# A change to a kernel

A Trainium2 kernel in raw Bass. Each change is traced through the code before it is run; then its result is given, and at the end why.

## The inputs

From the reference program:

~~~python
D_MODEL = 1024
BATCH = 1
SEQ = 2048
DEPTH = 1
DEC_BATCH = 1
DEC_SEQ = 64
PAST_LEN = 512
CHUNK = 64
Q_BLOCK = 128
MIX_WIDTH = D_MODEL
GLA_WIDTH = MIX_WIDTH // 2
GLA_HEADS = 4
GLA_DV = GLA_WIDTH // GLA_HEADS
GLA_DK = GLA_DV // 2
GLA_KEY = GLA_HEADS * GLA_DK
GATE_RANK = 16
GATE_NORM = 16.0
SB_WIDTH = MIX_WIDTH - GLA_WIDTH
SB_HEADS = 8
SB_HD = SB_WIDTH // SB_HEADS
D_FF = 4 * D_MODEL
EPS = 1e-6
SPLITS = (GLA_KEY, GLA_KEY, GLA_WIDTH, GLA_WIDTH, GATE_RANK, SB_WIDTH, SB_WIDTH, SB_WIDTH)
IN_COLS = sum(SPLITS)
SPLIT_IDX = [int(i) for i in np.cumsum(SPLITS)[:-1]]
kernel_name = 'gla_stickbreaking_hybrid_stream_step'
_drawn_inputs = setup_inputs
def setup_inputs(seed: int = 0) -> dict:
    key = jax.random.key(seed)
    ks = jax.random.split(key, 20)
    f32 = jnp.float32
    nrm = lambda k, s, sc: jax.random.normal(k, s, f32) * sc
    return {
        'x_prompt': nrm(ks[0], (BATCH, SEQ, D_MODEL), 1.0),
        'x_sample': nrm(ks[1], (DEC_BATCH, DEC_SEQ, D_MODEL), 1.0),
        'cache_sb_k': nrm(ks[2], (DEPTH, DEC_BATCH, PAST_LEN, SB_HEADS, SB_HD), 1.0),
        'cache_sb_v': nrm(ks[3], (DEPTH, DEC_BATCH, PAST_LEN, SB_HEADS, SB_HD), 1.0),
        'state_gla': nrm(ks[4], (DEPTH, DEC_BATCH, GLA_HEADS, GLA_DK, GLA_DV), 0.5),
        'norm1_g': 1.0 + nrm(ks[5], (DEPTH, D_MODEL), 0.02),
        'w_in': nrm(ks[6], (DEPTH, D_MODEL, IN_COLS), D_MODEL ** -0.5),
        'w_a2': nrm(ks[7], (DEPTH, GATE_RANK, GLA_KEY), GATE_RANK ** -0.5),
        'b_a2': nrm(ks[8], (DEPTH, GLA_KEY), 0.1),
        'q_norm_g': 1.0 + nrm(ks[9], (DEPTH, SB_HD), 0.02),
        'k_norm_g': 1.0 + nrm(ks[10], (DEPTH, SB_HD), 0.02),
        'gla_norm_g': 1.0 + nrm(ks[11], (DEPTH, GLA_DV), 0.02),
        'w_out': nrm(ks[12], (DEPTH, MIX_WIDTH, D_MODEL), MIX_WIDTH ** -0.5),
        'norm2_g': 1.0 + nrm(ks[13], (DEPTH, D_MODEL), 0.02),
        'w_up': nrm(ks[14], (DEPTH, D_MODEL, D_FF), D_MODEL ** -0.5),
        'w_down': nrm(ks[15], (DEPTH, D_FF, D_MODEL), D_FF ** -0.5),
    }
def setup_inputs(seed=0):
    import zlib
    import numpy as np
    out = dict(_drawn_inputs(seed))
    spreads = {}
    factors = {'q_norm_g': 52.858, 'gla_norm_g': 6.638, 'norm2_g': 3.265}
    for name, (base, spread) in spreads.items():
        noise = np.random.default_rng([zlib.crc32(name.encode()), seed]).standard_normal(out[name].shape)
        drawn = base * np.exp(spread * noise) if base else spread * noise
        out[name] = __import__('jax').numpy.asarray(drawn.astype(out[name].dtype))
    for name, factor in factors.items():
        out[name] = (out[name] * factor).astype(out[name].dtype)
    return out
~~~

## The kernel

This version passes the check below. Parts that the changes do not touch are left out, as marked.

~~~python
from collections import namedtuple
from contextlib import ExitStack
import concourse.bass as bass
from concourse import mybir
F32 = mybir.dt.float32
F32R = mybir.dt.float32r
ALU = mybir.AluOpType
ACT = mybir.ActivationFunctionType
AX = mybir.AxisListType
P = 128
D = 1024
KC = D // P
SEQ, DEC, PAST = 2048, 64, 512
TILES = SEQ // P + 1
ROWS = TILES * P
KEYS = SEQ + PAST + P
NEW_KEY_COL = SEQ + PAST
GLA_HEADS, DK, DV = 4, 64, 128
SB_HEADS, HD = 8, 64
RANK = 16
GATE_NORM = 16.0
D_FF = 4 * D
EPS = 1e-6
NEG = -(2.0 ** 100)
CHUNK = 64
LEVELS = (32, 16, 8, 4, 2, 1)
C_GQK, C_GV, C_GATE, C_ALR, C_SQ, C_SK, C_SV = 0, 512, 1024, 1536, 1552, 2064, 2576
G_QK, G_V, G_GATE, SB_Q, SB_K, SB_V = range(6)
GROUP_COLS = (C_GQK, C_GV, C_GATE, C_SQ, C_SK, C_SV)
NG = len(GROUP_COLS)
FULL_BLOCKS = 3
BT = 4
LAST_BT = TILES - FULL_BLOCKS * BT
NB = FULL_BLOCKS + 1
NTS = [BT] * FULL_BLOCKS + [LAST_BT]
ROWS_BEFORE = [sum(NTS[:b]) for b in range(NB + 1)]
NC = PAST // P
PAIRS = KC // 2
W_RING = 5
# ... lines 40 to 43 left out
DCOLS = (NL + 1) * P
SCOLS = NL * CHUNK + P
Use = namedtuple("Use", "at key by")
class Pool:
    def __init__(self, nc, tag):
        self.nc, self.tag, self.ctx, self.semaphores = nc, tag, ExitStack(), []
# ... lines 50 to 55 left out
            self.nc.all_engine_barrier()
        return done
    def sb(self, name, shape, dt=F32):
# ... lines 59 to 64 stand in the diff
    def sems(self, name, n):
        return [self.sem(f"{name}{i}") for i in range(n)]
    def block(self):
        return self.ctx.enter_context(self.nc.Block())
def raw(ap):
    return ap.bitcast(F32)
# ... lines 71 to 76 left out
class Streams:
    def __init__(self, *streams):
        self.streams = [[next(s), s] for s in streams]
    def to(self, pos):
# ... lines 81 to 89 left out
class Ring:
    def __init__(self, banks, uses):
        self.banks, self.uses = banks, sorted(uses)
        self.index = {u.key: k for k, u in enumerate(self.uses)}
        self.counts = {by: [sum(u.by == by for u in self.uses[:k + 1]) for k in range(len(self.uses))] for by in "AD"}
    def full(self, *key):
# ... lines 96 to 106 left out
class Front:
    def __init__(self):
        self.slots = [(b, g, j) for b in range(NB) for g in range(NG) for j in range(NTS[b])]
        self.number = {s: n for n, s in enumerate(self.slots)}
        self.end_all = len(self.slots) * SLOT
        self.items = [("c", t) for t in range(NC)] + [s for s in self.slots if s[1] in (SB_Q, SB_K)]
        self.item = {s: c for c, s in enumerate(self.items)}
        kept = [s for s in self.slots if s[1] not in (SB_Q, SB_K)]
        self.kept = {s: q for q, s in enumerate(kept)}
        by = {G_GATE: "D", SB_Q: "D", SB_K: "D", SB_V: "D"}
        self.pj = Ring(4, [Use(self.start(*s), s, by.get(s[1], "A")) for s in self.slots])
        tt = []
        for b in range(NB):
            for j in range(NTS[b]):
                if b == 0:
                    at = (-4.5e3, 3e3, 8.4e3, 13.8e3)[j]
                elif j < 3:
                    at = self.end(b - 1, SB_V, j + 1) + 20
                else:
                    at = self.end(b, 0, j - 3) + 20
                tt += [Use(at + a, ("x", b, j, a), "D") for a in range(2)]
                tt.append(Use(self.end(b, G_V, j) + 40, ("la", b, j, 0), "D"))
            for a in range(2):
                tt.append(Use(self.end(b, 0, 2 + a) + 60, ("alr", b, 0, a), "D"))
        for s in self.items:
            tt.append(Use(self.item_at(s) + 11000, ("t", self.item[s], 0, 0), "D"))
        self.tt = Ring(2, tt)
        self.p0, self.T = [], []
        first = [self.start(b, G_GATE, 1) for b in range(NB)] + [self.end_all]
        for b in range(NB):
            for j in range(NTS[b]):
                T = (first[b + 1] - first[b]) / NTS[b]
                self.p0.append(first[b] + j * T)
                self.T.append(T)
        order = (("pt", 0.0, "A"), ("pd00", 0.06, "A"), ("pd01", 0.06, "A"), ("pd10", 0.16, "A"), ("pd11", 0.16, "A"),
                 ("sc0", 0.38, "D"), ("sc1", 0.38, "D"), ("pu0", 0.50, "D"), ("pu1", 0.50, "D"),
                 ("sc2", 0.66, "D"), ("sc3", 0.66, "D"), ("po0", 0.92, "A"), ("po1", 0.92, "A"))
        self.gp = Ring(2, [Use(self.gla(t, x) + k, (name, t), by) for t in range(TILES) for k, (name, x, by) in enumerate(order)])
# ... lines 145 to 162 left out
def phase_front(nc, x, cache_k, cache_v, norm_g, w_in, w_a2, b_a2, qg, kg, ident, gla_g, state_in, sum_mats, end_mat, score_mask,
                qT, kT, vS, new_k, new_v, gqk, gv, sgate, la, mix, new_state):
    plan = Front()
    tiles = [(b, j) for b in range(NB) for j in range(NTS[b])]
    NW = NB * NG * PAIRS
    with Pool(nc, "fr") as m:
# ... lines 169 to 175 left out
        xh = m.sb("xh", [P, KC, LAST_BT * P], F32R)
        xl = m.sb("xl", [P, KC, LAST_BT * P], F32R)
# ... lines 178 to 221 left out
        tt = m.ps("tt", [P, 2, 512])
        gp = m.ps("gp", [P, 2, 512])
        s_c, s_cg, s_cl, s_cs = m.sem("consts"), m.sem("consts_gain"), m.sem("consts_gla"), m.sem("consts_set")
        s_x, s_sq, s_r1, s_rx, s_xn, s_xh = m.sems("x", 3), m.sem("sq"), m.sem("r1"), m.sem("rx"), m.sem("xn"), m.sem("xh")
# ... lines 226 to 228 left out
        s_tt, s_tta, s_ttd = m.sem("tt"), m.sem("tta"), m.sem("ttd")
# ... lines 230 to 258 left out
        def _(sp):
# ... lines 260 to 700 left out
        def _(dve):
# ... lines 702 to 730 left out
            def ranks():
                for b in range(NB):
                    half = NTS[b] * P // 2
# ... lines 734 to 831 left out
            def new_states():
                for t in range(TILES):
                    p = t % 2
                    for c in range(2):
# ... lines 836 to 844 left out
                        for a in range(2):
                            src = st[:, p, c, a]
# ... lines 847 to 853 left out
            def level_sums(pair, x):
                for t in range(TILES):
                    yield plan.gla(t, x)
                    for i in range(NL):
                        for e in range(2):
# ... lines 859 to 864 left out
                            part = sm[:, hd, i * CHUNK:(i + 1) * CHUNK].rearrange("p (n l) -> p n l", l=LEVELS[i])
# ... lines 866 to 876 left out
        def _(pool):
# ... lines 878 to 947 left out
MTS = [2, 4, 4, 4, 3]
MB = len(MTS)
MT = max(MTS)
W = MT * P
# ... lines 952 to 954 left out
FG = 256
FC = FG // P
NFG = D_FF // FG
OG = D // FG
UGENS, DGENS = OG // 2 + NFG, OG // 2 + NFG
BANKS = 4
MG = 3
UT = 4
# ... lines 963 to 972 left out
def attention_units(jobs):
    units = []
    for k, job in enumerate(jobs):
        for e, h in enumerate(job.heads):
            for i in range(0, 1 if job.sample else PROMPT[job.block], 2):
                pair = [(MTS[-1] - 1, job.keys)] if job.sample else [(i + d, FIRST[job.block] + i + d + 1) for d in range(2)]
                hi = pair[-1][1]
                while hi > 0:
                    lo = (hi - 1) // UT * UT
# ... lines 982 to 984 left out
                    hi = lo
# ... lines 986 to 989 left out
def value_loads(jobs, units):
    first, after = [], {}
# ... lines 992 to 1000 left out
        for e, lo, hi, at in parts:
# ... lines 1002 to 1008 left out
        for e, lo, hi, at in parts:
# ... lines 1010 to 1037 left out
        for part in range(1, len(up_banks(b, 0))):
# ... lines 1039 to 1048 left out
def on_u(kind, g, b=0):
    return (g + (b > 0)) % 2 == 1 if kind == "out" else g > 0 if kind == "up" else g == NFG - 1
def up_gen(kind, b, g):
    first = b * UGENS - (b > 0)
    if kind == "out":
        return first + g // 2
    if kind == "up":
        return first + OG // 2 + (b > 0) + g - 1
    return MB * UGENS - 1 if b == MB - 1 else (b + 1) * UGENS - 1 + OG // 2
def down_gen(kind, b, g):
    return b * DGENS + (g // 2 if kind == "out" else OG // 2 if kind == "up" else OG // 2 + 1 + g)
def up_cuts(b, g):
    n = TOKENS[b]
    if g == 0 and n > 2 * P:
        return [(0, 2 * P), (2 * P, n - 2 * P)]
    return [(0, n)] if n <= 512 else [(0, n // 2), (n // 2, n // 2)]
# ... lines 1065 to 1070 stand in the diff
    def __init__(self):
        self.use, self.start, self.end = {}, [], []
        self.u_end, self.d_end = [], []
        at = 0.0
        def bank(key, cost):
            self.use[key] = len(self.end)
            self.start.append(at)
            self.end.append(at + cost)
            return at + cost
        for kind, b, g, j in dense_order():
            if kind in ("mix", "hid"):
                for a in range(1 if kind == "mix" else 2):
                    at = bank((kind, b, j, a), 4 * T_TR)
            elif kind == "out":
                at = bank((kind, b, g, j), 3 * KC * T_256)
                if j == MTS[b] - 1:
                    (self.u_end if on_u(kind, g, b) else self.d_end).append(len(self.end))
            elif kind == "up" and g == 0:
                if j == 0 and b == 0:
                    at += CHAIN
                f, i = up_banks(b, g)[j]
                at = bank((kind, b, g, f, i), 3 * KC * (up_cuts(b, g)[i][1] / 2.4 + T_MM))
                if j == len(up_banks(b, g)) - 1:
                    self.d_end.append(len(self.end))
            elif kind == "up":
                for f in range(FC):
                    cost = 3 * KC * sum(n / 2.4 + T_MM for _, n in up_cuts(b, g))
                    for i, _ in enumerate(up_cuts(b, g)):
                        end = bank((kind, b, g, f, i), cost)
                    at = end
                self.u_end.append(len(self.end))
            else:
                for n in range(2):
                    at = bank((kind, b, g, j, n), 3 * FC * T_512)
                if j == MTS[b] - 1:
                    (self.u_end if on_u(kind, g, b) else self.d_end).append(len(self.end))
        self.total = at
        first = [self.start[self.use["mix", b, 0, 0]] for b in range(MB)]
        last = [self.end[self.use["mix", b, 1 if b else MTS[0] - 1, 0]] for b in range(MB)]
        self.region = [(-100e3, 0.0)] + [(last[b], first[b + 1]) for b in range(MB - 1)]
    def full(self, *key):
# ... lines 1112 to 1116 left out
def weave(plan, ranges, streams, parts):
    for b in range(MB):
        lo, hi = plan.region[b]
        first, n = ranges[b]
        slots = n + 5
        for i in range(slots):
            s = i - 1
            def unit(k):
                return first + s - k if 0 <= s - k < n else None
            for k, part in enumerate(parts):
# ... lines 1127 to 1134 stand in the diff
    ranges = []
    for b in range(MB):
        mine = [k for k, un in enumerate(units) if jobs[un.job].block == b]
        ranges.append((mine[0], len(mine)))
# ... lines 1139 to 1152 left out
    with Pool(nc, "st") as m:
# ... lines 1154 to 1168 left out
        ms = m.sb("ms", [P, KC // 2, W])
        mg = m.sb("mg", [P, MG, 512])
        xh = m.sb("xh", [P, KC, W], F32R)
        xl = m.sb("xl", [P, KC, W], F32R)
# ... lines 1173 to 1184 stand in the diff
        tp = m.ps("tp", [P, 512])
        po = m.ps("po", [P, 512])
        dp = m.ps("dp", [P, BANKS, 512])
        names = ("c", "cr", "cs", "z", "ab", "ex", "ln", "sp", "ss", "gt", "sc", "w", "tr", "wh", "wl", "pv", "oh", "of", "mh", "ml")
        (s_c, s_cr, s_cs, s_z, s_ab, s_ex, s_ln, s_sp, s_ss, s_gt, s_sc, s_w, s_tr, s_wh, s_wl, s_pv, s_oh, s_of, s_mh,
# ... lines 1190 to 1204 stand in the diff
            at = plan.done("out", b, OG - 1, j)
            if j >= 3:
                at = max(at, plan.done("hid", b, j - 3, 1))
            return min(at + after, plan.begun("hid", b, j, 0))
        def gen_start(end, i):
            return -60e3 if i == 0 else plan.end[end[i - 1] - 1]
        @block.sync
        def _(sp):
            sp.dma_start(idt[:], ident).then_inc(s_c, 16)
            sp.dma_start(dm, diag_mask).then_inc(s_c, 16)
            def load_kq(k):
# ... lines 1216 to 1221 left out
                def load(dst, src):
                    sp.dma_start(raw(dst).rearrange("p (e n) -> p e n", e=ne), src.rearrange("e p n -> p e n")).then_inc(s_kq[p], 16)
                load(kt[:, p, 0:ne * job.keys * P], kT[h0:h0 + ne, :, key0:key0 + job.keys * P])
                for half in range(2):
                    ps = slice(64 * half, 64 * half + 64)
                    load(qh[ps, p, 0:ne * nq], qT[h0:h0 + ne, 0:64, q0:q0 + nq])
                    load(ql[ps, p, 0:ne * nq], qT[h0:h0 + ne, 64:128, q0:q0 + nq])
            def load_v(k, e, lo, hi, at):
                job = jobs[k]
                key0 = SEQ if job.sample else 0
                slot = value_slot(jobs, k, e, lo)
# ... lines 1233 to 1268 stand in the diff
                        t = rows_before[b] + j
                        p = t % MG
                        if t < MG:
                            yield -70e3
                        else:
                            pb = max(i for i in range(MB) if rows_before[i] <= t - MG)
                            pj = t - MG - rows_before[pb]
                            yield plan.done("mix", pb, pj, 0)
                            sp.wait_ge(s_full, plan.full("mix", pb, pj, 0))
                        sp.dma_start(mg[:, p], rows(mix, t)).then_inc(s_mg[p], 16)
# ... lines 1279 to 1288 left out
            def row_stores():
                for b in range(MB):
                    for j in range(MTS[b]):
                        yield plan.done("down", b, NFG - 1, j, 1)
                        sp.wait_ge(s_fd, plan.full("down", b, NFG - 1, j, 1))
# ... lines 1294 to 1315 left out
        def _(pe):
# ... lines 1317 to 1343 left out
            def values(u):
                un = units[u]
                group = units[u - un.members + 1:u + 1]
                for at, count in sorted({value_need[un.job, un.e, un.lo + c] for c in range(un.n)}):
                    pe.wait_ge(s_v[at], count)
# ... lines 1349 to 1352 left out
                for k, (c, half) in enumerate(order):
                    cols = slice(sum(x.n <= c for x in group) * P, un.members * P)
                    slot = value_slot(jobs, un.job, un.e, un.lo + c)
# ... lines 1356 to 1358 left out
            def free(k):
                if k >= BANKS:
                    pe.wait_ge(s_fd, k - BANKS + 1)
            def mix_tile(b, j):
                t = rows_before[b] + j
                k = plan.use["mix", b, j, 0]
                yield plan.start[k]
                free(k)
                pe.wait_ge(s_mg[t % MG], 16 * (t // MG + 1))
# ... lines 1368 to 1373 stand in the diff
                free(k)
# ... lines 1375 to 1390 stand in the diff
                mm.then_inc(s_full, 1)
            def hid_tile(b, j):
                for a2 in range(2):
# ... lines 1394 to 1396 left out
                    if a2 == 0:
                        pe.wait_ge(s_hn, rows_before[b] + j + 1)
                    for c in range(4):
                        q = 4 * a2 + c
                        mm = pe.transpose(dp[:, k % BANKS, c * P:(c + 1) * P], hn[:, j % 3, q * P:(q + 1) * P], idt[:])
                    mm.then_inc(s_full, 1)
            def first_up_part(b, part):
                f, i = up_banks(b, 0)[part]
                at, size = up_cuts(b, 0)[i]
                k = plan.use["up", b, 0, f, i]
# ... lines 1407 to 1430 stand in the diff
                    n = 0
                    for q, (ww, xx) in enumerate(((hi, xh), (hi, xl), (lo, xh))):
# ... lines 1433 to 1438 stand in the diff
                                mm = pe.matmul(dp[:, k % BANKS, 0:size], ww[:, c, f * P:(f + 1) * P], xx[:, c, at:at + size],
                                               start=(q == 0 and c == 0), stop=(q == 2 and c == KC - 1))
                                if q == 2 and c == KC - 1:
                                    mm.then_inc(s_full, 1)
            def down_tile(b, gg, j):
                p = gg % 2
                for n in range(2):
# ... lines 1446 to 1464 stand in the diff
            def dense():
                for kind, b, gg, j in dense_order():
                    if kind == "mix":
                        yield from mix_tile(b, j)
                    elif kind == "out":
                        yield from out_tile(b, gg, j)
                    elif kind == "hid":
# ... lines 1472 to 1490 left out
        def _(act):
# ... lines 1492 to 1513 left out
            def transposed(u):
# ... lines 1515 to 1518 left out
                act.activation(wh[:, 0:un.n, un.side * P:(un.side + 1) * P],
                               tp[:, 0:un.n * P].rearrange("p (c k) -> p c k", k=P), ACT.Copy).then_inc(s_wh, 1)
            def output(u):
# ... lines 1522 to 1528 left out
                act.activation(ms[main:main + HD, un.h // 2, tile * P:(un.tile + 1) * P], po[other:other + HD, 0:un.members * P],
                               ACT.Copy).then_inc(s_oh, 1)
            def mixed_high():
                for b in range(MB):
                    for j in range(MTS[b]):
                        k = plan.use["mix", b, j, 0]
                        yield plan.end[k] + 1
                        act.wait_ge(s_full, k + 1)
                        if j == 0:
                            act.wait_ge(s_of, outs_done(b))
# ... lines 1539 to 1561 stand in the diff
                        for a2 in range(1 if kind == "mix" else 2):
                            k = plan.use[kind, b, j, a2]
                            yield plan.end[k]
                            act.wait_ge(s_full, k + 1)
                            act.activation(xh[:, 4 * a2:4 * a2 + 4, j * P:(j + 1) * P],
                                           dp[:, k % BANKS].rearrange("p (c k) -> p c k", k=P), ACT.Copy).then_inc(s_hi, 1)
            def squares():
                for b in range(MB):
                    for j in range(MTS[b]):
                        yield chain_start(b, j, 600.0)
                        act.wait_ge(s_fd, plan.full("out", b, OG - 1, j))
                        if j >= 3:
                            act.wait_ge(s_full, plan.full("hid", b, j - 3, 1))
                        elif b:
                            act.wait_ge(s_full, plan.full("hid", b - 1, MTS[b - 1] - 1, 1))
                        act.activation(hn[:, j % 3], ya[:, b % 2, j], ACT.Square, accum_out=ss[:, j % 3, 0:1]).then_inc(s_sq, 1)
            def hidden():
                for b in range(MB):
                    for gg in range(NFG):
                        for n, (f, i) in enumerate(up_banks(b, gg)):
# ... lines 1582 to 1585 left out
                            act.wait_ge(s_full, k + 1)
                            act.activation(u, u, ACT.Relu).then_inc(s_rl, 1)
# ... lines 1588 to 1608 left out
        def _(dve):
# ... lines 1610 to 1638 left out
            def transposed(u):
                un = units[u]
                dve.wait_ge(s_wh, u + 1)
                part = slice(un.side * P, (un.side + 1) * P)
                dve.tensor_tensor(wl[:, 0:un.n, part], tp[:, 0:un.n * P].rearrange("p (c k) -> p c k", k=P),
                                  raw(wh[:, 0:un.n, part]), ALU.subtract).then_inc(s_wl, 1)
            def output(u):
# ... lines 1646 to 1648 left out
                part = ms[main:main + HD, un.h // 2, tile * P:(un.tile + 1) * P]
# ... lines 1650 to 1670 left out
            def residuals():
                for b in range(MB):
                    for gg in range(OG):
                        for j in range(MTS[b]):
# ... lines 1675 to 1679 left out
                            part = ya[:, b % 2, j, gg * FG:(gg + 1) * FG]
# ... lines 1681 to 1703 left out
            def sums():
                for b in range(MB):
                    for gg in range(NFG):
                        for j in range(MTS[b]):
                            for n in range(2):
                                k = plan.use["down", b, gg, j, n]
                                yield plan.end[k]
                                dve.wait_ge(s_full, k + 1)
                                dve.wait_ge(s_fd, plan.full("down", b, gg - 1, j, n) if gg else plan.full("out", b, OG - 1, j))
                                part = ya[:, b % 2, j, n * 512:(n + 1) * 512]
                                dve.tensor_tensor(part, part, dp[:, k % BANKS], ALU.add).then_inc(s_fd, 1)
# ... lines 1715 to 1727 left out
        @block.gpsimd
        def _(pool):
# ... lines 1730 to 1746 stand in the diff
                        t = rows_before[b] + j
                        yield chain_start(b, j, 1700.0)
                        pool.wait_ge(s_cs, 3)
                        pool.wait_ge(s_sq, t + 1)
                        pool.tensor_scalar(ss[:, j % 3, 1:2], ss[:, j % 3, 0:1], 1.0 / D, EPS, ALU.mult, ALU.add).then_inc(s_msq, 1)
                        pool.wait_ge(s_msq, t + 1)
                        pool.tensor_tensor(ss[:, j % 3, 2:3], ss[:, j % 3, 1:2], half_pow[:], ALU.pow).then_inc(s_rs, 1)
# ... lines 1754 to 1758 left out
    for half in LEVELS:
# ... lines 1760 to 1769 left out
def layer(nc, x, ck, cv, state_in, norm1, w_in, w_a2, b_a2, qg, kg, gla_g, w_out, norm2, w_up, w_down,
          ident, diag_mask, sum_mats, end_mat, score_mask, y, new_k, new_v, new_state):
    def scratch(name, *shape):
        return nc.dram_tensor(name, shape, F32, kind="Internal").ap()
    qT = scratch("q_t", SB_HEADS, P, ROWS)
    kT = scratch("k_t", SB_HEADS, P, KEYS)
    vS = scratch("v_split", KEYS, SB_HEADS * 2 * HD)
# ... lines 1777 to 1785 stand in the diff
    from concourse import mybir as _mybir
    from concourse.bass_utils import run_bass_kernel_spmd as _run
    x = _np.concatenate([inputs["x_prompt"][0], inputs["x_sample"][0], _np.zeros((P - DEC, D), _np.float32)], 0)
    arrays = {"x": x, "cache_k": inputs["cache_sb_k"][0, 0], "cache_v": inputs["cache_sb_v"][0, 0].reshape(PAST, SB_HEADS * HD),
              "state_in": inputs["state_gla"][0, 0]}
    for name in ("norm1_g", "w_in", "w_a2", "b_a2", "q_norm_g", "k_norm_g", "gla_norm_g", "w_out", "norm2_g", "w_up", "w_down"):
# ... lines 1792 to 1800 left out
    args = [nc.dram_tensor(name, a.shape, _mybir.dt.from_np(a.dtype), kind="ExternalInput").ap() for name, a in arrays.items()]
    outs = {"y": (SEQ + DEC, D), "new_k": (SEQ + DEC, 512), "new_v": (SEQ + DEC, 512), "new_state": (2, GLA_HEADS, DK, DV)}
    for name, shape in outs.items():
        args.append(nc.dram_tensor(f"out_{name}", shape, F32, kind="ExternalOutput").ap())
# ... lines 1805 to 1811 left out
~~~

## The check

Each version is built for the chip and then run in the instruction-level simulator with its race detector on. The run must end, and the outputs must be finite and agree with the reference within bounds. A version can fail by a data race, a semaphore race, a deadlock, NaN or inf, wrong values, a read of memory that it has not written, or a refusal by the build. The simulator fills memory that was never written with NaN and refuses most reads of bytes that still belong to an earlier tile. The race detector takes semaphore waits and drains, with what follows from them, as order. Queue order serves between TensorE's matmuls and transposes, except in the row-tile case below; on another engine it does not order a compute instruction's write after an earlier compute instruction's read, whatever the distance. It also counts as data races, when nothing orders them, two engines on one PSUM bank and 32-partition quadrant, reads included; two matmuls from different row tiles of one tiling mode into one bank and quadrant; and two Pool instructions in which different Q7 cores both read or both write the same 16 partitions, the cores being counted from each operand's start partition. A wait on an engine's compute instruction covers its earlier compute instructions. Most reads of SBUF or PSUM bytes last written under another tensor's name are refused, padding included.

## Change 1, to the kernel above

~~~diff
--- before.py
+++ after.py
@@ -59,6 +59,10 @@
         return self.ctx.enter_context(self.nc.sbuf_tensor(f"{self.tag}_{name}", shape, dt))
     def ps(self, name, shape, dt=F32):
         return self.ctx.enter_context(self.nc.psum_tensor(f"{self.tag}_{name}", shape, dt))
+    def twice(self, name, shape):
+        with self.nc.sbuf_tensor(f"{self.tag}_{name}_raw", shape, F32) as plain:
+            pass
+        return plain, self.sb(name, shape, F32R)
     def sem(self, name):
         self.semaphores.append(self.nc.alloc_semaphore(f"{self.tag}_{name}"))
         return self.semaphores[-1]
@@ -1065,6 +1069,36 @@
 def up_banks(b, g):
     cuts = range(len(up_cuts(b, g)))
     return [(f, i) for i in cuts for f in range(FC)] if g == 0 else [(f, i) for f in range(FC) for i in cuts]
+def weight_gens(side):
+    gens = []
+    for b in range(MB + 1):
+        if side == "u":
+            gens += [] if b == MB else [("out", g) for g in range(OG) if on_u("out", g, b)]
+            gens += [("down", NFG - 1)] if b else []
+            gens += [] if b == MB else [("up", g) for g in range(1, NFG)]
+        elif b < MB:
+            gens += [("out", g) for g in range(OG) if not on_u("out", g, b)]
+            gens += [("up", 0)] + [("down", g) for g in range(NFG - 1)]
+    return gens
+class Weights:
+    def __init__(self, side, seen):
+        self.gens = weight_gens(side)
+        self.first, self.slot, self.count, self.over, self.splits = [], {}, {}, {}, [0]
+        held, loads = [], [0, 0, 0]
+        for i, gen in enumerate(self.gens):
+            first = gen not in seen
+            if first:
+                seen[gen] = side, i
+            self.first.append(first)
+            self.splits.append(self.splits[-1] + first)
+            for part in ("raw", "hi", "lo") if first else ("hi", "lo"):
+                n = len(held)
+                self.slot[i, part] = n % 3
+                self.over[i, part] = held[n - 3] if n >= 3 else None
+                held.append((i, part))
+                if part == "raw" or not first:
+                    loads[n % 3] += 1
+                    self.count[i, part] = 16 * loads[n % 3]
 CHAIN = 3000.0
 T_MM, T_256, T_512, T_TR = 13.0, 120.0, 227.0, 110.0
 class Plan:
@@ -1127,8 +1161,10 @@
                 part(unit)
                 streams.to(lo + (hi - lo) * (i + (k + 1) / len(parts)) / slots - 1.0)
     streams.to(plan.total + 1e9)
-def phase_stream(nc, qT, kT, vS, ident, diag_mask, mix, x, w_out, norm_g, w_up, w_down, y):
+def phase_stream(nc, qT, kT, vS, ident, diag_mask, mix, x, w_out, norm_g, w_up, w_down, w_split, y):
     plan = Plan()
+    first_use = {}
+    wts_u, wts_d = Weights("u", first_use), Weights("d", first_use)
     jobs = attention_jobs()
     units = attention_units(jobs)
     NU = len(units)
@@ -1173,12 +1209,8 @@
         ya = m.sb("ya", [P, 2, MT, D])
         hn = m.sb("hn", [P, 3, D])
         ss = m.sb("ss", [P, 3, 3])
-        ur = m.sb("ur", [P, KC, FG])
-        uh = m.sb("uh", [P, KC, FG], F32R)
-        ul = m.sb("ul", [P, KC, FG], F32R)
-        dr = m.sb("dr", [P, FC, D])
-        dh = m.sb("dh", [P, FC, D], F32R)
-        dl = m.sb("dl", [P, FC, D], F32R)
+        ru, wu = m.twice("wu", [P, 3, KC * FG])
+        rd, wd = m.twice("wd", [P, 3, KC * FG])
         th = m.sb("th", [P, 2, FC, W], F32R)
         tl = m.sb("tl", [P, 2, FC, W], F32R)
         z = m.ps("z", [P, 2, 512])
@@ -1190,15 +1222,16 @@
          s_ml) = [m.sem(n) for n in names]
         s_gb = m.sem("gb")
         s_kq, s_v = m.sems("kq", 2), m.sems("v", NK // UT)
-        names = ("full", "fd", "hi", "ur", "uh", "ul", "dr", "dh", "dl", "rl", "th", "sr", "sq", "msq", "rs", "hn")
-        (s_full, s_fd, s_hi, s_ur, s_uh, s_ul, s_dr, s_dh, s_dl, s_rl, s_th, s_sr, s_sq, s_msq, s_rs, s_hn) = [m.sem(n) for n in names]
+        names = ("full", "fd", "hi", "uh", "ul", "us", "dh", "dl", "ds", "rl", "th", "sr", "sq", "msq", "rs", "hn")
+        (s_full, s_fd, s_hi, s_uh, s_ul, s_us, s_dh, s_dl, s_ds, s_rl, s_th, s_sr, s_sq, s_msq, s_rs, s_hn) = [m.sem(n) for n in names]
+        s_u, s_d = m.sems("u", 3), m.sems("d", 3)
         s_mg, s_x, s_yo = m.sems("mg", MG), m.sems("x", MT), m.sems("yo", MT)
         block = m.block()
         rows_before = [sum(MTS[:b]) for b in range(MB + 1)]
         cuts_before = [[sum(FC * len(up_cuts(i, q)) for i in range(b) for q in range(NFG)) +
                         sum(FC * len(up_cuts(b, q)) for q in range(g)) for g in range(NFG)] for b in range(MB)]
-        uh2, ul2, ur2 = [t[:].rearrange("p c n -> p (c n)").rearrange("p (f n) -> p f n", n=D) for t in (uh, ul, ur)]
-        dr8, dh8, dl8 = [t[:].rearrange("p f n -> p (f n)").rearrange("p (c n) -> p c n", n=FG) for t in (dr, dh, dl)]
+        by_k, by_f = [[[t[:, q].rearrange("p (c n) -> p c n", n=n) for q in range(3)] for t in (wu, wd)] for n in (FG, D)]
+        raw_k, raw_f = [[[t[:, q].rearrange("p (c n) -> p c n", n=n) for q in range(3)] for t in (ru, rd)] for n in (FG, D)]
         def outs_done(b):
             return outs[ranges[b][0] + ranges[b][1]]
         def chain_start(b, j, after):
@@ -1233,36 +1266,80 @@
                 cols = slice(job.heads[e] * 2 * HD, (job.heads[e] + 1) * 2 * HD)
                 sp.dma_start(raw(v[:, slot:slot + hi - lo]), vS[key0 + lo * P:key0 + hi * P, cols]
                              .rearrange("(t p) c -> p t c", p=P)).then_inc(s_v[at], 16)
+            def piece(gen, half):
+                kind, g = gen
+                return w_split[{"out": 0, "up": OG, "down": OG + NFG}[kind] + g, :, half]
+            def plain(gen):
+                kind, g = gen
+                if kind == "down":
+                    return w_down[g * FG:(g + 1) * FG, :].rearrange("(f p) n -> p f n", p=P)
+                return (w_out if kind == "out" else w_up)[:, g * FG:(g + 1) * FG].rearrange("(c p) n -> p c n", p=P)
+            def stored(gen):
+                side, i = first_use[gen]
+                if side == "u":
+                    sp.wait_ge(s_us, 32 * wts_u.splits[i + 1])
+                else:
+                    sp.wait_ge(s_ds, 32 * wts_d.splits[i + 1])
             def up_loads():
-                i = 0
-                for b in range(MB + 1):
-                    groups = [] if b == MB else [("out", g) for g in range(OG) if on_u("out", g, b)]
-                    groups += [("down", NFG - 1)] if b else []
-                    groups += [] if b == MB else [("up", g) for g in range(1, NFG)]
-                    for kind, g in groups:
-                        yield -80e3 if i == 0 else gen_start(plan.u_end, i - 1)
-                        if i:
-                            sp.wait_ge(s_ul, 2 * i)
-                        if kind == "down":
-                            sp.dma_start(ur2, w_down[g * FG:, :].rearrange("(c p) n -> p c n", p=P)).then_inc(s_ur, 16)
+                def vacated(i, part):
+                    if wts_u.over[i, part]:
+                        q, what = wts_u.over[i, part]
+                        if what == "raw":
+                            sp.wait_ge(s_ul, 2 * wts_u.splits[q + 1])
                         else:
-                            src = (w_out if kind == "out" else w_up)[:, g * FG:(g + 1) * FG]
-                            sp.dma_start(ur[:], src.rearrange("(c p) n -> p c n", p=P)).then_inc(s_ur, 16)
-                        i += 1
+                            sp.wait_ge(s_full, plan.u_end[q])
+                            if wts_u.first[q]:
+                                sp.wait_ge(s_us, 32 * wts_u.splits[q + 1])
+                for i, gen in enumerate(wts_u.gens):
+                    yield -80e3 if i == 0 else gen_start(plan.u_end, i - 1)
+                    if wts_u.first[i]:
+                        vacated(i, "raw")
+                        at = wts_u.slot[i, "raw"]
+                        sp.dma_start((raw_f if gen[0] == "down" else raw_k)[0][at], plain(gen)).then_inc(s_u[at], 16)
+                    else:
+                        stored(gen)
+                        vacated(i, "hi")
+                        at = wts_u.slot[i, "hi"]
+                        sp.dma_start(raw(wu[:, at]), piece(gen, 0)).then_inc(s_u[at], 16)
+                    if i and wts_u.first[i - 1]:
+                        sp.wait_ge(s_ul, 2 * wts_u.splits[i])
+                        for half, part in enumerate(("hi", "lo")):
+                            sp.dma_start(piece(wts_u.gens[i - 1], half), raw(wu[:, wts_u.slot[i - 1, part]])).then_inc(s_us, 16)
+                    if not wts_u.first[i]:
+                        yield gen_start(plan.u_end, i)
+                        vacated(i, "lo")
+                        at = wts_u.slot[i, "lo"]
+                        sp.dma_start(raw(wu[:, at]), piece(gen, 1)).then_inc(s_u[at], 16)
             def down_loads():
-                for b in range(MB):
-                    for k in range(DGENS):
-                        i = b * DGENS + k
-                        yield -80e3 if i == 0 else gen_start(plan.d_end, i - 1)
-                        if i:
-                            sp.wait_ge(s_dl, 2 * i)
-                        if k <= OG // 2:
-                            g = 2 * k + (b > 0)
-                            src = w_out[:, g * FG:(g + 1) * FG] if k < OG // 2 else w_up[:, 0:FG]
-                            sp.dma_start(dr8, src.rearrange("(c p) n -> p c n", p=P)).then_inc(s_dr, 16)
+                def vacated(i, part):
+                    if wts_d.over[i, part]:
+                        q, what = wts_d.over[i, part]
+                        if what == "raw":
+                            sp.wait_ge(s_dl, 2 * wts_d.splits[q + 1])
                         else:
-                            f = k - OG // 2 - 1
-                            sp.dma_start(dr[:], w_down[f * FG:(f + 1) * FG, :].rearrange("(c p) n -> p c n", p=P)).then_inc(s_dr, 16)
+                            sp.wait_ge(s_full, plan.d_end[q])
+                            if wts_d.first[q]:
+                                sp.wait_ge(s_ds, 32 * wts_d.splits[q + 1])
+                for i, gen in enumerate(wts_d.gens):
+                    yield -80e3 if i == 0 else gen_start(plan.d_end, i - 1)
+                    if wts_d.first[i]:
+                        vacated(i, "raw")
+                        at = wts_d.slot[i, "raw"]
+                        sp.dma_start((raw_f if gen[0] == "down" else raw_k)[1][at], plain(gen)).then_inc(s_d[at], 16)
+                    else:
+                        stored(gen)
+                        vacated(i, "hi")
+                        at = wts_d.slot[i, "hi"]
+                        sp.dma_start(raw(wd[:, at]), piece(gen, 0)).then_inc(s_d[at], 16)
+                    if i and wts_d.first[i - 1]:
+                        sp.wait_ge(s_dl, 2 * wts_d.splits[i])
+                        for half, part in enumerate(("hi", "lo")):
+                            sp.dma_start(piece(wts_d.gens[i - 1], half), raw(wd[:, wts_d.slot[i - 1, part]])).then_inc(s_ds, 16)
+                    if not wts_d.first[i]:
+                        yield gen_start(plan.d_end, i)
+                        vacated(i, "lo")
+                        at = wts_d.slot[i, "lo"]
+                        sp.dma_start(raw(wd[:, at]), piece(gen, 1)).then_inc(s_d[at], 16)
             def mix_loads():
                 for b in range(MB):
                     for j in range(MTS[b]):
@@ -1368,6 +1445,27 @@
                 for c in range(4):
                     mm = pe.transpose(dp[:, k % BANKS, c * P:(c + 1) * P], mg[:, t % MG, c * P:(c + 1) * P], idt[:])
                 mm.then_inc(s_full, 1)
+            def high_ready(side, i):
+                if side == "u" and wts_u.first[i]:
+                    pe.wait_ge(s_uh, 2 * wts_u.splits[i + 1])
+                elif side == "u":
+                    pe.wait_ge(s_u[wts_u.slot[i, "hi"]], wts_u.count[i, "hi"])
+                elif wts_d.first[i]:
+                    pe.wait_ge(s_dh, 2 * wts_d.splits[i + 1])
+                else:
+                    pe.wait_ge(s_d[wts_d.slot[i, "hi"]], wts_d.count[i, "hi"])
+            def low_ready(side, i):
+                if side == "u" and wts_u.first[i]:
+                    pe.wait_ge(s_ul, 2 * wts_u.splits[i + 1])
+                elif side == "u":
+                    pe.wait_ge(s_u[wts_u.slot[i, "lo"]], wts_u.count[i, "lo"])
+                elif wts_d.first[i]:
+                    pe.wait_ge(s_dl, 2 * wts_d.splits[i + 1])
+                else:
+                    pe.wait_ge(s_d[wts_d.slot[i, "lo"]], wts_d.count[i, "lo"])
+            def halves(side, i, views):
+                w = wts_u if side == "u" else wts_d
+                return [views[side == "d"][w.slot[i, part]] for part in ("hi", "lo")]
             def out_tile(b, gg, j):
                 k = plan.use["out", b, gg, j]
                 yield plan.start[k]
@@ -1375,16 +1473,17 @@
                 if gg == 0:
                     pe.wait_ge(s_fd, plan.full("mix", b, j, 0))
                     pe.wait_ge(s_ml, rows_before[b] + j + 1)
-                if j == 0 and on_u("out", gg, b):
-                    pe.wait_ge(s_ul, 2 * (up_gen("out", b, gg) + 1))
-                elif j == 0:
-                    pe.wait_ge(s_dl, 2 * (down_gen("out", b, gg) + 1))
-                hi, lo = (uh, ul) if on_u("out", gg, b) else (dh8, dl8)
+                side, i = ("u", up_gen("out", b, gg)) if on_u("out", gg, b) else ("d", down_gen("out", b, gg))
+                if j == 0:
+                    high_ready(side, i)
+                hi, lo = halves(side, i, by_k)
                 n = 0
-                for q, (xx, ww) in enumerate(((xh, hi), (xh, lo), (xl, hi))):
+                for q, (xx, ww) in enumerate(((xh, hi), (xl, hi), (xh, lo))):
                     for c in range(KC):
                         if n:
                             yield plan.start[k] + n * T_256
+                        if j == 0 and q == 2 and c == 0:
+                            low_ready(side, i)
                         mm = pe.matmul(dp[:, k % BANKS, 0:FG], xx[:, c, j * P:(j + 1) * P], ww[:, c, :],
                                        start=(q == 0 and c == 0), stop=(q == 2 and c == KC - 1))
                         n += 1
@@ -1407,24 +1506,29 @@
                 cost = (plan.end[k] - plan.start[k]) / (3 * KC)
                 yield plan.start[k]
                 free(k)
+                gen = down_gen("up", b, 0)
                 if part == 0:
-                    pe.wait_ge(s_dl, 2 * (down_gen("up", b, 0) + 1))
+                    high_ready("d", gen)
                 if f == 0:
                     pe.wait_ge(s_fd, plan.full("hid", b, MTS[b] - 1 if i else 1, 1))
+                hi, lo = halves("d", gen, by_k)
                 n = 0
-                for q, (ww, xx) in enumerate(((dh8, xh), (dh8, xl), (dl8, xh))):
+                for q, (ww, xx) in enumerate(((hi, xh), (hi, xl), (lo, xh))):
                     for c in range(KC):
                         if n:
                             yield plan.start[k] + n * cost
                         n += 1
+                        if part == 0 and q == 2 and c == 0:
+                            low_ready("d", gen)
                         mm = pe.matmul(dp[:, k % BANKS, 0:size], ww[:, c, f * P:(f + 1) * P], xx[:, c, at:at + size],
                                        start=(q == 0 and c == 0), stop=(q == 2 and c == KC - 1))
                 mm.then_inc(s_full, 1)
             def up_tile(b, gg):
                 cuts = up_cuts(b, gg)
                 yield plan.begun("up", b, gg, 0, 0)
-                pe.wait_ge(s_ul, 2 * (up_gen("up", b, gg) + 1))
-                hi, lo = uh, ul
+                gen = up_gen("up", b, gg)
+                high_ready("u", gen)
+                hi, lo = halves("u", gen, by_k)
                 for f in range(FC):
                     ks = [plan.use["up", b, gg, f, i] for i in range(len(cuts))]
                     cost = (plan.end[ks[0]] - plan.start[ks[0]]) / (3 * KC)
@@ -1433,6 +1537,8 @@
                         for c in range(KC):
                             yield plan.start[ks[0]] + n * cost
                             n += 1
+                            if f == 0 and q == 2 and c == 0:
+                                low_ready("u", gen)
                             for k, (at, size) in zip(ks, cuts):
                                 if q == 0 and c == 0:
                                     free(k)
@@ -1446,19 +1552,19 @@
                     k = plan.use["down", b, gg, j, n]
                     yield plan.start[k]
                     free(k)
+                    side, i = ("u", up_gen("down", b, gg)) if on_u("down", gg) else ("d", down_gen("down", b, gg))
                     if j == 0 and n == 0:
-                        if on_u("down", gg):
-                            pe.wait_ge(s_ul, 2 * (up_gen("down", b, gg) + 1))
-                        else:
-                            pe.wait_ge(s_dl, 2 * (down_gen("down", b, gg) + 1))
+                        high_ready(side, i)
                         pe.wait_ge(s_fd, plan.full("up", b, gg, FC - 1, len(up_cuts(b, gg)) - 1))
-                    hi, lo = (uh2, ul2) if on_u("down", gg) else (dh, dl)
+                    hi, lo = halves(side, i, by_f)
                     at = 0
-                    for q, (tt, ww) in enumerate(((th, hi), (th, lo), (tl, hi))):
+                    for q, (tt, ww) in enumerate(((th, hi), (tl, hi), (th, lo))):
                         for f in range(FC):
                             if at:
                                 yield plan.start[k] + at * T_512
                             at += 1
+                            if j == 0 and n == 0 and q == 2 and f == 0:
+                                low_ready(side, i)
                             mm = pe.matmul(dp[:, k % BANKS, :], tt[:, p, f, j * P:(j + 1) * P], ww[:, f, n * 512:(n + 1) * 512],
                                            start=(q == 0 and f == 0), stop=(q == 2 and f == FC - 1))
                     mm.then_inc(s_full, 1)
@@ -1539,23 +1645,34 @@
                         act.activation(xh[:, KC // 2:KC, j * P:(j + 1) * P], ms[:, :, j * P:(j + 1) * P], ACT.Copy).then_inc(s_mh, 1)
             def up_splits():
                 for i in range(MB * UGENS):
+                    if not wts_u.first[i]:
+                        continue
                     yield gen_start(plan.u_end, i)
-                    act.wait_ge(s_ur, 16 * (i + 1))
+                    at, to = wts_u.slot[i, "raw"], wts_u.slot[i, "hi"]
+                    act.wait_ge(s_u[at], wts_u.count[i, "raw"])
                     if i:
                         act.wait_ge(s_full, plan.u_end[i - 1])
-                        act.wait_ge(s_ul, 2 * i)
+                        act.wait_ge(s_ul, 2 * wts_u.splits[i])
+                        if wts_u.first[i - 1]:
+                            act.wait_ge(s_us, 32 * wts_u.splits[i])
                     for k in range(2):
-                        c = slice(4 * k, 4 * k + 4)
-                        act.activation(uh[:, c], ur[:, c], ACT.Copy).then_inc(s_uh, 1)
+                        c = slice(1024 * k, 1024 * k + 1024)
+                        act.activation(wu[:, to, c], ru[:, at, c], ACT.Copy).then_inc(s_uh, 1)
             def down_splits():
                 for i in range(MB * DGENS):
+                    if not wts_d.first[i]:
+                        continue
                     yield gen_start(plan.d_end, i)
-                    act.wait_ge(s_dr, 16 * (i + 1))
+                    at, to = wts_d.slot[i, "raw"], wts_d.slot[i, "hi"]
+                    act.wait_ge(s_d[at], wts_d.count[i, "raw"])
                     if i:
                         act.wait_ge(s_full, plan.d_end[i - 1])
-                        act.wait_ge(s_dl, 2 * i)
+                        act.wait_ge(s_dl, 2 * wts_d.splits[i])
+                        if wts_d.first[i - 1]:
+                            act.wait_ge(s_ds, 32 * wts_d.splits[i])
                     for k in range(2):
-                        act.activation(dh[:, k], dr[:, k], ACT.Copy).then_inc(s_dh, 1)
+                        c = slice(1024 * k, 1024 * k + 1024)
+                        act.activation(wd[:, to, c], rd[:, at, c], ACT.Copy).then_inc(s_dh, 1)
             def high_halves():
                 for kind, b, _, j in dense_order():
                     if kind in ("mix", "hid"):
@@ -1730,17 +1847,24 @@
             pool.memset(half_pow[:], -0.5).then_inc(s_cs, 1)
             def up_rests():
                 for i in range(MB * UGENS):
+                    if not wts_u.first[i]:
+                        continue
+                    at, hi, lo = [wts_u.slot[i, part] for part in ("raw", "hi", "lo")]
                     for k in range(2):
                         yield gen_start(plan.u_end, i)
-                        c = slice(4 * k, 4 * k + 4)
-                        pool.wait_ge(s_uh, 2 * i + k + 1)
-                        pool.tensor_tensor(ul[:, c], ur[:, c], raw(uh[:, c]), ALU.subtract).then_inc(s_ul, 1)
+                        c = slice(1024 * k, 1024 * k + 1024)
+                        pool.wait_ge(s_uh, 2 * wts_u.splits[i] + k + 1)
+                        pool.tensor_tensor(wu[:, lo, c], ru[:, at, c], raw(wu[:, hi, c]), ALU.subtract).then_inc(s_ul, 1)
             def down_rests():
                 for i in range(MB * DGENS):
+                    if not wts_d.first[i]:
+                        continue
+                    at, hi, lo = [wts_d.slot[i, part] for part in ("raw", "hi", "lo")]
                     for k in range(2):
                         yield gen_start(plan.d_end, i)
-                        pool.wait_ge(s_dh, 2 * i + k + 1)
-                        pool.tensor_tensor(dl[:, k], dr[:, k], raw(dh[:, k]), ALU.subtract).then_inc(s_dl, 1)
+                        c = slice(1024 * k, 1024 * k + 1024)
+                        pool.wait_ge(s_dh, 2 * wts_d.splits[i] + k + 1)
+                        pool.tensor_tensor(wd[:, lo, c], rd[:, at, c], raw(wd[:, hi, c]), ALU.subtract).then_inc(s_dl, 1)
             def scales():
                 for b in range(MB):
                     for j in range(MTS[b]):
@@ -1777,9 +1901,10 @@
     gqk, gv = scratch("gla_qk", ROWS, 512), scratch("gla_v", ROWS, 512)
     sgate, la = scratch("gate", ROWS, 512), scratch("log_a", ROWS, 256)
     mix = scratch("mix", ROWS, 512)
+    w_split = scratch("w_split", OG + 2 * NFG, P, 2, KC * FG)
     phase_front(nc, x, ck, cv, norm1, w_in, w_a2, b_a2, qg, kg, ident, gla_g, state_in, sum_mats, end_mat, score_mask,
                 qT, kT, vS, new_k, new_v, gqk, gv, sgate, la, mix, new_state)
-    phase_stream(nc, qT, kT, vS, ident, diag_mask, mix, x, w_out, norm2, w_up, w_down, y)
+    phase_stream(nc, qT, kT, vS, ident, diag_mask, mix, x, w_out, norm2, w_up, w_down, w_split, y)
 def kernel(**inputs):
     import numpy as _np
     import concourse.bacc as _bacc
~~~

### Trace

1. Hunks in order.
- `Pool.twice`: one address range under two names, `_raw` F32 and an F32R one.
- `weight_gens`/`Weights`: tables `first`, `slot`, `count`, `over`, `splits` per side, sharing `seen`.
- `phase_stream`: new argument `w_split`; `first_use` is passed to both `Weights` calls.
- Buffers: six of `ur..dl` go; `ru/wu` and `rd/wd` [P,3,2048] come.
- Semaphores: `ur`, `dr` go; `us`, `ds`, `u`×3, `d`×3 come.
- Views `by_k`, `by_f`, `raw_k`, `raw_f`.
- SP `up_loads`/`down_loads`: raw loads, stores of split halves to `w_split`, reloads.
- PE: `high_ready`, `low_ready`, `halves`; the lo product moves last in `out_tile` and `down_tile`.
- ACT splits and Pool rests: skipped when not first.
- `layer`: DRAM scratch `w_split`.

2. Space. The old six tensors are 6 × 8 KiB per partition. The new ones are 2 × 3 × 8 KiB, also 48 KiB, provided the second allocation in `twice` reuses the freed range. Growth is nil. Semaphores rise by six; the total cannot be formed from the printed lines.

3. Shapes and generation counts. OG = 1024/256 = 4, NFG = 4096/256 = 16, UGENS = DGENS = 18. On side u, b=0 gives out 1, out 3, up 1..15: 17 generations, indices 0..16. Each of b=1..4 gives out 0, out 2, down 15, up 1..15: 18. b=5 gives down 15: 1. The total is 17 + 72 + 1 = 90 = `MB * UGENS`. On side d each b gives 2 + 1 + 15 = 18, total 90. `up_gen("out", 1, 0)` = 18 − 1 + 0 = 17, matching the list. The indices agree.

4. Two names over one range: can a read see bytes last written under the other name? Generation 0 of u is first: raw slot 0, hi slot 1, lo slot 2. The DMA writes `raw_k[0][0]` (name `ru`), and ACT and Pool read `ru[:, at]`. ACT and Pool write `wu[:, to]` and `wu[:, lo]`, which PE and the store DMA read under `wu`. Reloads write `raw(wu[:, at])`, a bitcast of `wu`. Each reader takes the name of the last writer, so this closes.

5. Slot reuse between first generations on u. Generation 1 puts raw in slot 0 over raw of 0; `vacated` waits `s_ul >= 2 * wts_u.splits[1]` = 2, which covers Pool's two reads and, through `s_uh`, ACT's. Its hi in slot 1 goes over hi of 0: ACT waits `s_full` for `u_end[0]`, `s_ul >= 2` and `s_us >= 32`, covering PE, Pool and the store. Pool's write of lo follows ACT through `s_uh >= 2*1 + 1`. A middle trip, i=10, uses `s_ul >= 20` and `s_us >= 320` in the same way. Ordered.

6. PE ready waits. A first generation i waits `s_uh >= 2*splits[i+1]` for hi and `s_ul` of the same count for lo, both halves done. A reload waits its slot's semaphore at `count`, cumulative per slot in multiples of 16. `low_ready` sits before the first product with lo, at q == 2, in all four consumers. The reordered products still have `start` on the first and `stop` on the last. Nothing open here.

7. Who is "first" for each block? `wts_u, wts_d = Weights("u", first_use), Weights("d", first_use)` builds the whole u list, all batches, before d. In u the condition is `on_u("out", g, b)` = (g + (b>0)) % 2 == 1. For b=1, g=0 gives 1, so ("out", 0) stands at u index 17 and ("out", 2) at 18. Neither was seen before in u, so `seen[("out", 0)] = ("u", 17)`.
On side d, b=0: g=0 gives (0+0)%2 = 0, so d generation 0 is ("out", 0), already in `seen`. Hence `wts_d.first[0]` is False, and likewise `first[1]` for ("out", 2). Is the split copy available when d generation 0, in the first batch, wants it?

8. Following it. `down_loads` at i=0 takes the else branch: `stored(("out", 0))` finds side "u", i=17 and executes `sp.wait_ge(s_us, 32 * wts_u.splits[18])`. All u generations 0..17 are first (out 1, out 3, up 1..15, out 0), so `splits[18]` = 18 and the wait is `s_us >= 576`.
`s_us` is incremented only in `up_loads`, by two stores of 16 per first generation, at the next trip: generation 17's stores come at trip i=18. The SP engine issues those stores itself.

9. Could SP issue them before that wait? The d trip yields position −80e3, while u trip 18 yields `gen_start(plan.u_end, 17)`, the planned end of a PE group of batch 0 or later, a positive time. The merging code in `Streams` is left out, but the positions are its keys, and a generator's own order is fixed. With the wait placed first, SP blocks on a semaphore that only its own later instructions raise.

10. Would a different merge help? No. PE's `out_tile(0, 0, j)` calls `high_ready("d", 0)`, waiting `s_d[0] >= 16`, raised only by the DMA after the 576 wait. Generation 17's split on ACT waits `s_full` at `plan.u_end[16]`, i.e. up 15 of batch 0, whose matmuls PE issues after the batch's out tiles. The stores of generation 17 wait `s_ul >= 36`, after that split. So out 0 of batch 0 needs the store, the store needs up 15 of batch 0, and that needs out 0 of batch 0. The cycle closes on data alone.

11. The remaining first cases. On d, up 0 (i=2) is first: its raw part has slot number 4, after two reloads of two slots each. `over` for that raw is ("hi/lo" of generation 0), and `vacated` then waits `s_full` at `d_end[0]`. Ordered, but unreachable. For down 15 in u, first use is index 19 and it reloads afterwards on the same side, in program order. Out 1 and out 3 on d in b=1 wait `s_us` for u generations 0 and 1, long past; that direction is sound.

12. Weighing. Steps 4 to 6 find no unordered access or unwritten read before the block in step 8. The fault met first is the wait `s_us >= 576` at d generation 0, certain on every schedule, since it depends on work that follows it. The forecast is that the run never ends: deadlock, in the dense part's first out group or already on SP before it.

Verdict before the run: it deadlocks (chance of passing: 2 in 100).

### Result

The version deadlocked.

~~~text
DeadlockException: Deadlock detected!
simulate(): machine quiescent with 12 timeline(s) still parked — deadlock:
  Core 0: SP waits for an instruction of its own.
  Core 0: SP is stuck at I-10391 (DMACopy, kernel.py:1333): st_us (Sem132) is 0 and must be >= 576. SP I-10410 (DMACopy, kernel.py:1307) would add 16, but comes 14 instructions after this wait, on the same engine; 39 more instructions would add to it.
  Core 0: PL is stuck at I-38908 (TensorTensor, kernel.py:1857): st_uh (Sem130) is 2 and must be >= 3. ACT I-27217 (Activation, kernel.py:1660) would add 1, but comes 57 instructions after I-27118, where ACT is stuck; 37 more instructions would add to it.
  Core 0: PE is stuck at I-11962 (EventSemaphore, just before kernel.py:1409): st_kq1 (Sem122) is 80 and must be >= 160. SP I-10402 (DMACopy, kernel.py:1256) would add 16, but comes 8 instructions after I-10391, where SP 
~~~

## Trying a fix

Steps 7 to 10 found this: SP's `st_us` wait for 576 is step 8's 32 × 18, and the store adding to it comes 14 instructions later on SP. `first` must mark the side that uses a generation in batch 0; swapping the `Weights` calls would only move the fault.

~~~diff
--- before.py
+++ after.py
@@ -1087,5 +1087,5 @@
         held, loads = [], [0, 0, 0]
         for i, gen in enumerate(self.gens):
-            first = gen not in seen
+            first = gen not in seen and on_u(*gen) == (side == "u")
             if first:
                 seen[gen] = side, i
~~~

`on_u(*gen)` defaults to batch 0, so out 0 and out 2 become first on d, and u generations 17 and 18 wait for `s_ds` at 32 and 64, stored much earlier. Each side has 18 first generations, 36 in all, the size of `w_split`. The new risk is u's sequence of two reloads, then down 15 as first; its slots and counts follow from `held` and `loads`, and its `vacated` waits from `over`. Space is unchanged. The left-out merge and a hidden later fault remain. Chance of passing: 83 in 100.

The patched version passed the check.

The pass confirms that d generation 0 no longer waits for later work and that u's mixed run of reloads and a first generation keeps its order under the check; the patched version was not run on a chip. The patch cures the fault and gives up no part of the change: each generation is still split once and then reloaded. It leaves `stored` and every other wait as written.

## Why change 1 failed

A generation's first producer has to be able to split and store it without waiting for work behind the other side's first use; here that is the side that uses it in batch 0. `first = gen not in seen` followed the order in which the two `Weights` were built, although the two sides run side by side and an "out" group changes side after batch 0.

Before the change, both sides loaded plain weights for each generation, so neither waited for a store of the other. A chip would hang too: the code's own order makes an in-order SP wait for its own later work.

The trace in hindsight. Steps 7, 8 and 10 decided it. Step 11 is false where it says of up 0 on side d that "its raw part has slot number 4". Four parts are held before it, so its held index is 4 and its slot is 4 % 3 = 1, over the low half of generation 0.

Step 9 leaned on the left-out merging code of `Streams`. The message settles that doubt by listing the first store after the wait on SP. In the run PE parked earlier than its out group, on `st_kq1`, behind the blocked SP. Step 2 assumed that the freed range is reused; the build accepted the space. In the patched version up 0 on side d is the third first generation, so its raw part has held index 6 and slot 0.

To carry over. When a split or cached copy is shared between two streams, check that the stream recorded as its first producer can make it without waiting for the other's first use. Work out the semaphore count of that first wait, and see whether reaching it needs work that comes after the wait, on the waiting engine itself or through another engine.
